# A change to a kernel

A Trainium2 kernel in raw Bass. Each change is traced through the code before it is run; then its result is given, and at the end why.

## The inputs

From the reference program:

~~~python
D_MODEL = 1024
BATCH = 1
SEQ = 256
DEPTH = 4
N_MIXERS = 3
ROPE_THETA = 500000.0
EPS = 1e-6
Q_BLOCK = 128
MASK_VALUE = -1e30
A_HEADS = 8
A_HEAD_DIM = D_MODEL // A_HEADS // 2
A_V_DIM = 2 * A_HEAD_DIM
A_ROT = A_HEAD_DIM // 4
B_HEADS = 16
B_Q_RANK = 384
B_KV_RANK = 256
B_NOPE = 64
B_ROPE = 32
B_V = 64
C_GROUPS = ((128, 1), (512, 4), (2048, 16))
C_HEADS = 16
C_HEAD_DIM = 64
C_ROT = C_HEAD_DIM // 4
C_BLOCK = 64
FFN_DIM = -(-8 * D_MODEL // (3 * 256)) * 256
N_A = (DEPTH + 2) // 3
N_B = (DEPTH + 1) // 3
N_C = DEPTH // 3
DEPTH_2 = 2
POOL_GROUPS = 4
POOL_GROUP_DIM = 64
POOL_WINDOWS = (2, 4, 8, 16)
D_POOL = POOL_GROUPS * POOL_GROUP_DIM
D_CONV = 256
CONV_WIDTH = 31
N_HEADS = 8
N_KV_HEADS = 2
HEAD_DIM = 64
D_ATTN = N_HEADS * HEAD_DIM
D_KV = N_KV_HEADS * HEAD_DIM
IDX_HEADS = 8
IDX_DIM = 64
TOPK_MAX = 256
ROPE_THETA_2 = 10000.0
N_BRANCH = 3
D_IN = sum(IN_SIZES)
D_FF = 2816
FFN_CONV_WIDTH = 3
LN_EPS = 1e-5
DEEPNORM_ALPHA = (2 * DEPTH_2) ** 0.25
def setup_inputs(seed=0):
    out = dict(first_inputs(seed))
    for name, value in second_inputs(seed + 1).items():
        if name != "x":
            out[name + "_2"] = value
    return out
def setup_inputs(seed=0):
    import zlib
    import numpy as np
    out = dict(_drawn_inputs(seed))
    spreads = {}
    factors = {'final_norm': 2.731,
     'a_subln': 2.762,
     'b_q_norm': 8.0,
     'b_kv_norm': 7.553,
     'b_in_2': 5.649,
     'conv_dw_b_2': 8.0,
     'conv_ln_g_2': 8.0,
     'conv_ln_b_2': 21.382,
     'ffn_dw_b_2': 6.285,
     'pool_scale_2': 4.004}
    for name, (base, spread) in spreads.items():
        noise = np.random.default_rng([zlib.crc32(name.encode()), seed]).standard_normal(out[name].shape)
        drawn = base * np.exp(spread * noise) if base else spread * noise
        out[name] = jnp.asarray(drawn.astype(out[name].dtype))
    for name, factor in factors.items():
        out[name] = (out[name] * factor).astype(out[name].dtype)
    return out
~~~

## The kernel

This version passes the check below. Parts that the changes do not touch are left out, as marked.

~~~python
import math
from contextlib import ExitStack
import numpy as np
import concourse.bass as bass
from concourse import mybir
F32 = mybir.dt.float32
F32R = mybir.dt.float32r
I32 = mybir.dt.int32
ALU = mybir.AluOpType
ACT = mybir.ActivationFunctionType
AX = mybir.AxisListType
P = 128
T = 256
NT = T // P
D = 1024
KT = D // P
FFN = 2816
FT = FFN // P
DEPTH, DEPTH_2 = 4, 2
EPS, LN_EPS = 1e-6, 1e-5
ALPHA = (2 * DEPTH_2) ** 0.25
A_HEADS = 8
B_HEADS, B_QR, B_KVR, B_NOPE, B_ROPE, B_V = 16, 384, 256, 64, 32, 64
C_HEADS, C_GROUPS = 16, 3
HD = 64
N_HEADS, N_KV, IDX_HEADS, TOPK = 8, 2, 8, 64
CONV_W, FCW = 31, 3
FF_2 = 2816
POOL_WINDOWS = (2, 4, 8, 16)
FILL, TAKEN, NEG = -3.0e38, float(np.float32(-3.3e38)), -1.0e30
ROTATED_BEFORE_C = 16
SLOTS = 3
UNIT = 2048
BANKS = 8
ROWS = [("attn_norm", 32), ("ffn_norm", 32), ("final_norm", 8), ("a_subln", 2), ("b_q_norm", 3),
# ... lines 36 to 39 left out
Z_POOL, Z_CONV, Z_Q, Z_K, Z_V, Z_QI, Z_KI, Z_WI, Z_GATE = 0, 256, 768, 1280, 1408, 1536, 2048, 2112, 2120
B_ROWS = ([(Z_POOL + P * i, P) for i in range(10)] + [(Z_K, HD), (Z_K + HD, HD)]
          + [(Z_QI + P * i, P) for i in range(4)] + [(Z_KI, HD)] + [(Z_GATE + P * i, P) for i in range(24)])
B_POOL, B_CONV, B_Q, B_K, B_QI, B_KI, B_GATE = 0, 2, 6, 10, 12, 16, 17
def row_starts():
    at, n = {}, 0
    for name, rows in ROWS:
        at[name] = n
        n += rows
    for l in range(DEPTH_2):
        at["b_in", l] = n
        n += len(B_ROWS)
    return at, n
ROW, N_ROWS = row_starts()
ROW_TILES = -(-N_ROWS // P)
class Item:
    def __init__(self, bank, free):
        self.bank, self.free, self.done, self.step_done, self.step_free = bank, free, 0, 0, 0
class Unit:
    def __init__(self, index, loads, span=0, step_done=0):
        self.index, self.loads, self.slot = index, loads, index % SLOTS
        self.span, self.done, self.step_done = span, 0, step_done
    def at(self, i):
        u = Unit(self.index + i * self.span, self.loads)
        u.done = self.done + i * self.step_done
        return u
def build(nc, t, stages=99):
    with ExitStack() as ctx:
        def sb(name, shape, dt=F32, where=None):
            return (where or ctx).enter_context(nc.sbuf_tensor(name, shape, dt))
        def sem(name):
            return ctx.enter_context(nc.semaphore(name))
# ... lines 72 to 81 left out
        tab = sb("tab", [P, 6, T])
        rotm = sb("rotm", [P, 3, P])
# ... lines 84 to 86 left out
        brow = sb("brow", [1, DEPTH_2, 136])
# ... lines 88 to 98 left out
        invf = sb("invf", [P, 1])
# ... lines 100 to 102 left out
        banks = [ctx.enter_context(nc.psum_tensor(f"bank{b}", [P, 512], F32)) for b in range(BANKS)]
        with ExitStack() as area:
            Q = sb("Q", [P, 6144], where=area)
            K = sb("K", [P, 6144], where=area)
            V = sb("V", [P, 6144], where=area)
# ... lines 108 to 110 left out
        with ExitStack() as area:
            G = sb("G", [P, 24 * T], where=area)
            Y = sb("Y", [P, 12 * T], where=area)
# ... lines 114 to 116 left out
            Z = sb("Z", [P, 4352], where=area)
# ... lines 118 to 139 left out
        lamv = K[:, 0:512].rearrange("p (v d) -> p v d", d=HD)
# ... lines 141 to 145 left out
        PADW = 32
# ... lines 147 to 167 left out
        consts_landed = sem("consts_landed")
        consts2_landed = sem("consts2_landed")
        cmask_landed = sem("cmask_landed")
        lam_landed = sem("lam_landed")
# ... lines 172 to 242 left out
        def row_loads(part):
            out = []
            def add(at, src, c0=0, c1=P):
                n, done = src.shape[0], 0
                while done < n:
                    r = at + done
                    m = min(n - done, P - r % P)
                    dst = prow1 if r < P else prow2[:, r // P - 1, :]
                    if (r >= P) == part:
                        out.append((dst[r % P:r % P + m, c0:c1], src[done:done + m, :]))
                    done += m
            for name, rows in ROWS:
                a = t[name]
                if len(a.shape) == 1:
                    a = a.rearrange("(r n) -> r n", n=P)
                elif len(a.shape) == 2:
                    a = a.rearrange("l (r n) -> (l r) n", n=P)
                else:
                    a = a.rearrange("l c (r n) -> (l c r) n", n=P)
                add(ROW[name], a)
            for l in range(DEPTH_2):
                b, at = t["b_in_2"][l], ROW["b_in", l]
                for first, n, col in ((B_POOL, 10, Z_POOL), (B_QI, 4, Z_QI), (B_GATE, 24, Z_GATE)):
                    add(at + first, b[col:col + n * P].rearrange("(r n) -> r n", n=P))
                add(at + B_K, b[Z_K:Z_K + 2 * HD].rearrange("(r n) -> r n", n=P))
                for half in range(2):
                    k0 = Z_K + HD * (1 - half)
                    add(at + B_K + 1, b[k0:k0 + HD].rearrange("(r n) -> r n", n=HD), HD * half, HD * half + HD)
                    add(at + B_KI, b[Z_KI:Z_KI + HD].rearrange("(r n) -> r n", n=HD), HD * half, HD * half + HD)
            return out
        def rows_of(name, l):
            w = t[name] if l is None else t[name][l]
            return w.rearrange("(k p) n -> p k n", p=P)
        def view(width):
            return lambda slot: slot[:, 0:UNIT // width * width].rearrange("p (k n) -> p k n", n=width)
        def block_loads(name, l, n0, width=256, at=0, k=KT):
            w = rows_of(name, l)
            cols = slice(n0, n0 + width) if isinstance(n0, int) else bass.ds(n0, width)
            return [(lambda s, a=a: view(UNIT // k)(s)[:, a:a + k // 2, at:at + width], w[:, a:a + k // 2, cols])
                    for a in (0, k // 2)]
        def deep_loads(name, l, k0, n0=0):
            w = rows_of(name, l)
            return [(lambda s, j=j: view(1024)(s)[:, j, :],
                     w[:, k0 + j, n0:n0 + 1024] if isinstance(k0, int)
                     else w[:, bass.ds(k0 + j, 1), n0:n0 + 1024].rearrange("p k n -> p (k n)")) for j in range(2)]
        def gate_loads(name, l, n0):
            w = rows_of(name, l)
            out = []
            for z in range(2):
                cols = slice(n0 + z * FFN, n0 + z * FFN + P) if isinstance(n0, int) else bass.ds(n0 + z * FFN, P)
                out.append((lambda s, z=z: view(256)(s)[:, :, z * P:(z + 1) * P], w[:, :, cols]))
            return out
        def by_class(x, natural):
            if len(x.shape) == 3:
                return x.rearrange("p m (u c) -> p m c u" if natural else "p m (c u) -> p m c u", c=4)
            return x.rearrange("p (u c) -> p c u" if natural else "p (c u) -> p c u", c=4)
# ... lines 299 to 301 left out
        def _(pe):
# ... lines 303 to 305 left out
            def count(s, n=1):
                tally[s.name] = tally.get(s.name, 0) + n
                return tally[s.name]
            def open_item(bank, released=True):
                if uses[bank]:
                    pe.wait_ge(bank_free[bank], uses[bank])
                uses[bank] += released
                return Item(bank, uses[bank])
            def close(ins, *what):
                n_done[0] += 1
                ins.then_inc(pe_done, 1)
                for w in what:
                    w.done = n_done[0]
            def next_unit(loads):
                u = Unit(total[0], loads)
                total[0] += 1
                units.append(u)
                pe.wait_ge(lo_ready, u.index + 1)
                return u
            def loop_units(loads, n, rounds, per):
                for j in range(n):
                    u = Unit(total[0] + j, lambda r, j=j: loads(r, j), span=n, step_done=per)
                    u.rounds = rounds
                    units.append(u)
                    yield u
            def parts(u, width):
                return view(width)(w_hi[u.slot]), view(width)(w_lo[u.slot])
            def product(out, a, b, first, last):
                for n, (x, y) in enumerate(((a[0], b[0]), (a[0], b[1]), (a[1], b[0]))):
                    mm = nc.tensor.matmul(out, x, y, start=(first and n == 0), stop=(last and n == 2),
                                          skip_group_check=True)
                return mm
            def tiles(outs, w, cols, src, k=KT, gate=None):
                for j in range(k):
                    if gate is not None:
                        pe.wait_ge(h_ready, gate + j + 1)
                    s = [x[:, j, :] for x in src]
                    for m, (o, c) in enumerate(zip(outs, cols)):
                        mm = product(o, [x[:, j, c:c + P] for x in w], s, j == 0 and m == 0, j == k - 1)
                return mm
            def halves(bank):
                return [banks[bank][:, 0:T], banks[bank][:, T:2 * T]]
            def token_major(out, w, cols, tt, k=KT, k0=0, last=True):
                for j in range(k):
                    mm = product(out, [x[:, k0 + j, tt * P:(tt + 1) * P] for x in h], [x[:, j, cols] for x in w],
                                 j == 0, last and j == k - 1)
                return mm
            h = (h_hi, h_lo)
            def stats(bank, col, src, ts):
                for tt in range(NT):
                    for n, j in enumerate(ts):
                        mm = nc.tensor.matmul(banks[bank][:, col + tt:col + tt + 1], src[:, j, tt * P:(tt + 1) * P],
                                              ones[:, 0:1], start=(n == 0), stop=(n == len(ts) - 1))
                return mm
            def spread(bank, at, col):
                for tt in range(NT):
                    mm = nc.tensor.matmul(banks[bank][:, at + tt * P:at + (tt + 1) * P],
                                          rs[:, col + tt:col + tt + 1].to_broadcast([P, P]), ident[:],
                                          start=True, stop=True)
                return mm
# ... lines 366 to 385 left out
            def rows2():
                pe.wait_ge(rows2_landed, 16 * len(row_loads(1)))
                out = []
                for j in range(0, ROW_TILES - 1, 4):
                    r = open_item(j // 4)
                    for jj in range(j, min(j + 4, ROW_TILES - 1)):
                        n = min(P, N_ROWS - (jj + 1) * P)
                        mm = nc.tensor.transpose(banks[r.bank][:, (jj - j) * P:(jj - j) * P + n], prow2[0:n, jj, :],
                                                 ident[0:n, 0:n])
                    close(mm, r)
                    out.append(r)
                items["rows2"] = out
            norm = [None]
            def norm_sums():
                if norm[0]:
                    pe.wait_ge(squares_ready, count(squares_ready, 4))
                    s = open_item(6)
                    close(stats(6, 0, sq, range(KT)), s)
                    items[norm[0]] = [s]
            def norm_spread():
                if norm[0]:
                    pe.wait_ge(rs_ready, count(rs_ready))
                    b = open_item(7)
                    close(spread(7, 0, 0), b)
                    items[norm[0]].append(b)
                    norm[0] = None
            def sums(bank, src, ready):
                x = open_item(bank)
                for j in range(KT):
                    if j % 2 == 0:
                        ready(j // 2)
                    mm = nc.tensor.matmul(banks[bank][:, 0:T], ones[:], src[:, j, :], start=(j == 0), stop=(j == KT - 1))
                close(mm, x)
                return x
            def final():
                x = sums(6, sq, lambda j: pe.wait_ge(squares_ready, count(squares_ready)))
                items["final"] = [x]
            def rotation(r, x, m, n=2 * T, lo=0, hi=P, i=None):
                pe.wait_ge(bank_free[x.bank], x.free if i is None else i * x.step_free + x.free)
                close(nc.tensor.matmul(banks[r.bank][lo:hi, 0:n], rotm[lo:hi, m, lo:hi],
                                       pre[x.pre][lo:hi, 0:n], start=True, stop=True), r)
            def deep(name, l, n_units, src, tag, bank0, ready, looped=False):
# ... lines 428 to 477 left out
            def wo(name, l, tag, bank0, src_items=None):
                base = None if src_items else count(h_ready, 4) - 4
                def ready(n, i):
                    if src_items:
                        x = src_items[n]
                        pe.wait_ge(bank_free[x.bank], x.free)
                    else:
                        pe.wait_ge(h_ready, base + n + 1)
                flat = [x[:].rearrange("p m n -> p (m n)") for x in h]
                deep(name, l, 4, flat, tag, bank0, ready)
# ... lines 488 to 518 left out
                def ready(n, i):
                    pe.wait_ge(hidden_ready, hid0 + 2 * n + 2 if i is None else i * 6 + (hid0 + 2 * n + 2))
                deep(name_down, l, 11, (hid_hi, hid_lo), (tag, "down"), 0, ready, looped=True)
            def transposes(hd, plan, expos):
                pe.wait_ge(probs_ready, count(probs_ready))
                out = []
                for g, moves in enumerate(plan):
                    it = open_item(4 + (hd * len(plan) + g) % 2)
                    for a, b in moves:
                        mm = nc.tensor.transpose(banks[it.bank][:, b:b + P], expos[hd % 3][:, a:a + P], ident[:])
                    close(mm, it)
                    out.append(it)
                return out
            plain = [[(T * tt + kt * P, kt * T + tt * P) for kt in range(2) for tt in range(NT)]]
            def attn_a(i):
# ... lines 534 to 563 left out
                S, TT, O = [], [], []
# ... lines 565 to 605 left out
            def attn_64(tag, heads, score_parts, pv_parts, plan, v_of, masked=True):
                S, TT, O = [], [], []
# ... lines 608 to 637 left out
            def attn_b(i):
# ... lines 639 to 668 left out
                for q in range(4):
# ... lines 670 to 672 left out
                    for m in range(2):
# ... lines 674 to 676 left out
                        for hh in range(2):
                            col = (2 * m + hh) * 96
                            for j in range(3):
                                mm = product(banks[x.bank][0:96, hh * T:(hh + 1) * T], [y[:, j, col:col + 96] for y in w],
                                             [y[:, j, :] for y in h], j == 0, j == 2)
                        close(mm, x, *([u] if m else []))
# ... lines 683 to 689 left out
                for half in range(2):
                    u = next_unit(deep_loads("b_w_kvb", 0, 0, half * 1024))
                    w = parts(u, 1024)
                    for m in range(4):
                        x = open_item(5 + m % 2)
                        for hh in range(2):
                            col = (2 * m + hh) * P
                            for j in range(2):
                                mm = product(halves(x.bank)[hh], [y[:, j, col:col + P] for y in w],
                                             [y[:, 3 + j, :] for y in h], j == 0, j == 1)
                        close(mm, x)
# ... lines 701 to 740 left out
                    def take(bank):
                        pe.wait_ge(bank_free[bank], g * shares[bank] + (uses0[bank] + seen[bank]))
                        seen[bank] += 1
                        x = Item(bank, uses0[bank] + seen[bank])
                        x.step_done, x.step_free = per, shares[bank]
                        return x
# ... lines 747 to 776 left out
                def scores(hd):
                    a = HD * (hd % 2)
                    out = []
                    for tt in range(NT):
                        q0, q1 = tt * P, (tt + 1) * P
                        out.append([(0, T, qT[a:a + HD, hd // 2, q0:q1], kT[a:a + HD, hd // 2, :])]
                                   + [(g * P + P, g * P + 2 * P, qT[a:a + HD, 8 * g + hd // 2, q0:q1],
                                       kT[a:a + HD, 8 * g + hd // 2, q0:q1]) for g in (1, 2)])
                    return out
# ... lines 786 to 788 left out
            def ln(tag, source):
                at = 0 if source and source[0].bank else 4
                if source:
                    m = sums(at, xT, lambda j: pe.wait_ge(bank_free[source[j].bank], source[j].free))
                else:
                    m = sums(at, xT, lambda j: pe.wait_ge(y_ready, 2 * j + 2))
                v = sums(at + 1, sq, lambda j: pe.wait_ge(squares_ready, count(squares_ready)))
                count(ln_ready, KT)
                items[tag] = m, v
            def mix(l):
                gate = count(h_ready, KT) - KT
                it, us = {}, []
                def pair(loads, bank, first=False, cols=(0, P)):
                    u = next_unit(loads)
                    x = open_item(bank)
                    close(tiles(halves(bank)[:len(cols)], parts(u, 256), cols, h, gate=gate if first else None), x, u)
                    us.append(u)
                    return x
                wz = rows_of("w_in_2", l)
                def twice(col, width):
                    return [(lambda s, z=z: view(256)(s)[:, :, width * z:width * (z + 1)], wz[:, :, col:col + width])
                            for z in range(2)]
                it["pool"] = pair(block_loads("w_in_2", l, Z_POOL), 0, first=True)
# ... lines 812 to 817 left out
                for n, (loads, cols) in enumerate(plan):
# ... lines 819 to 821 left out
                    if n:
                        r = open_item(4 + (n - 1) % 2)
                        rotation(r, xs[n - 1], 2, n=T if n == 1 else 2 * T)
                        rr.append(r)
                u = next_unit([(lambda s: view(256)(s)[:, :, 0:P], wz[:, :, Z_V:Z_V + P]),
                               (lambda s: view(256)(s)[:, :, P:P + 8], wz[:, :, Z_WI:Z_WI + 8])])
                v = open_item(2)
                for tt in range(NT):
                    o = banks[2][:, tt * 136:(tt + 1) * 136]
                    token_major(o, parts(u, 256), slice(0, 136), tt, last=False)
                    mm = nc.tensor.matmul(o, ones[0:1, :], brow[0:1, l, :], start=False, stop=True, skip_group_check=True)
                close(mm, v, u)
                us.append(u)
# ... lines 835 to 896 left out
                def flat(*xs):
                    return [x[:].rearrange("p m n -> p (m n)") for x in xs]
# ... lines 899 to 902 left out
                O = items[tag, "O"]
# ... lines 904 to 927 left out
                elif kind == "rms":
                    norm[0] = arg
                elif kind == "A":
                    attn_a(arg)
                elif kind == "B":
                    attn_b(arg)
                elif kind == "C":
                    attn_c(arg)
                elif kind == "ffn":
                    ffn("f_w_gu", "f_w_out", arg, ("ffn", arg))
                    last_add[0] = (("ffn", arg), "down")
                elif kind == "rows2":
                    rows2()
                elif kind == "final":
                    final()
                elif kind in ("ln", "ln_last"):
                    ln(arg, None if arg[0] == "ln_in_g_2" else items[last_add[0]])
                elif kind == "mix":
                    mix(arg)
                    last_add[0] = (("m", arg), "wo")
                elif kind == "ffn2":
                    ffn("w_up_2", "w_down_2", arg, ("ffn2", arg))
                    last_add[0] = (("ffn2", arg), "down")
                elif kind == "end":
                    end()
        @block.sync
        def _(sp):
            sp.dma_start(xrows, t["x"][0].rearrange("(t p) n -> p t n", p=P)).then_inc(x_landed, 16)
            def load(u, loads):
                for dst, src in loads:
                    sp.dma_start(dst(raw[u.slot]), src).then_inc(landed[u.slot], 16)
            n = 0
            while n < len(units):
                u = units[n]
                if n == 1:
                    sp.wait_ge(rows_landed, 16 * len(row_loads(0)))
                if not u.span:
                    if u.index >= SLOTS:
                        sp.wait_ge(lo_ready, u.index + 1 - SLOTS)
                    load(u, u.loads)
                    n += 1
                    continue
                body = units[n:n + u.span]
                first, last = u.rounds
                with sp.Fori(first, last) as i:
                    for b in body:
                        sp.wait_ge(lo_ready, i * b.span + (b.index + 1 - SLOTS))
                        load(b, b.loads(i))
                n += len(body)
            out = t["out"][0].rearrange("(t p) n -> p t n", p=P)
            for g in range(2):
                for x in items["end"][2 * g:2 * g + 2]:
                    sp.wait_ge(bank_free[x.bank], x.free)
                sp.dma_start(out[:, :, 512 * g:512 * (g + 1)], xrows[:, :, 512 * g:512 * (g + 1)]).then_inc(out_stored, 16)
            sp.wait_ge(out_stored, 32)
        @block.gpsimd
        def _(pool):
            gp = nc.gpsimd
            gp.memset(ones[:], 1.0).then_inc(ident_ready, 1)
            gp.memset(ident[:], 0.0).then_inc(ident_ready, 1)
            pool.wait_ge(ident_ready, 2)
            gp.affine_select(out=ident[:], in_=ident[:], compare_op=ALU.not_equal, fill=1.0, base=0,
                             pattern=[[-1, P]], channel_multiplier=1).then_inc(ident_ready, 1)
            for n in range(3):
                gp.memset(idle[:, n:n + 1], 0.0).then_inc(hidden_ready, 1)
            seen_m, seen_b, tiles_before = 0, 0, 0
            def split_hidden():
                def step(j, at, n, i=None):
                    k = tiles_before + n + 1
                    pool.wait_ge(product_ready, k if i is None else i * 3 + k)
                    gp.tensor_copy(hid_hi[:, at], hT[:, j, :]).then_inc(hid_step, 1)
                    pool.wait_ge(hid_step, k if i is None else i * 3 + k)
                    gp.tensor_tensor(hid_lo[:, at], hT[:, j, :], hid_hi[:, at].bitcast(F32),
                                     ALU.subtract).then_inc(hidden_ready, 1)
# ... lines 1002 to 1007 left out
            for kind, arg in phases():
                if kind == "B":
                    seen_b += 1
                    pool.wait_ge(kr_ready, seen_b)
                    gp.tensor_copy(kT[64:96, 0:B_HEADS, :],
                                   kr[64:96, :].unsqueeze(1).to_broadcast([32, B_HEADS, T])).then_inc(kr_spread, 1)
                if kind == "second":
                    pool.wait_ge(area_free, 1)
                    gp.memset(poolw[:], 0.0).then_inc(poolw_zeroed, 1)
# ... lines 1017 to 1057 left out
        def _(act):
            tally = {}
            fn = nc.scalar.activation
            def count(s, n=1):
                tally[s.name] = tally.get(s.name, 0) + n
                return tally[s.name]
            def done(x, i=None):
                act.wait_ge(pe_done, x.done if i is None else i * x.step_done + x.done)
            def freed(x):
                act.wait_ge(bank_free[x.bank], x.free)
            def free(ins, x):
                ins.then_inc(bank_free[x.bank], 1)
            def round_unit(slot, nth, i=None, step=0):
                act.wait_ge(landed[slot], 32 * nth if i is None else i * (32 * step) + 32 * nth)
                nc.scalar.copy(w_hi[slot][:], raw[slot][:]).then_inc(hi_ready, 1)
            def refill(u, i=None):
                if i is None and u.index + SLOTS >= total[0]:
                    return
                done(u, i)
                round_unit(u.slot, u.index // SLOTS + 2, i, u.span // SLOTS)
            late = []
            def refills(tag, hold=False):
                head, loop, tail = items[tag, "units"]
                if hold:
                    late.append((tail or head)[-1])
                    head, tail = (head, tail[:-1]) if tail else (head[:-1], tail)
                for u in head:
                    refill(u)
                if loop and loop[-1].at(2).index + SLOTS < total[0]:
                    with act.Fori(1, 3) as i:
                        for u in loop:
                            refill(u, i)
                elif loop:
                    for u in [u.at(i) for i in (1, 2) for u in loop]:
                        refill(u)
                for u in tail:
                    refill(u)
            for dst, src in row_loads(0):
                act.dma_start(dst, src).then_inc(rows_landed, 16)
            round_unit(0, 1)
            for dst, name in ((tab, "c_tab"), (rotm, "c_rotm"), (invf, "c_invf")):
                act.dma_start(dst[:], t[name]).then_inc(consts_landed, 16)
            for n, name in enumerate(("a_lambda_q1", "a_lambda_k1", "a_lambda_q2", "a_lambda_k2")):
                for l in range(2):
                    act.dma_start(lamv[:, 2 * n + l, :], t[name][l:l + 1, :].to_broadcast([P, HD])).then_inc(lam_landed, 16)
            for (a, b, col) in ((0, P, Z_V), (P, P + 8, Z_WI)):
                act.dma_start(brow[0:1, :, a:b], t["b_in_2"][:, col:col + b - a].unsqueeze(0)).then_inc(consts_landed, 16)
            def second():
                act.wait_ge(angles_ready, 2)
                fn(tabd[:, 1, :], red, ACT.Sin)
                fn(tabd[:, 0, :], scr, ACT.Sin, scale=-1.0, bias=eps[:, 2:3]).then_inc(sines_ready, 1)
            def rms(source, at, ordered):
                freed(items["start"][1])
                for j, x in enumerate(source):
                    freed(x)
                    for k in (2 * j, 2 * j + 1):
                        fn(ordered(h_hi[:, k, :], False), ordered(xT[:, k, :], True), ACT.Identity,
                           scale=pcol[:, at + k:at + k + 1], bias=eps[:, 3:4]).then_inc(hi_part, 1)
                for j in range(4):
                    s = slice(2 * j, 2 * j + 2)
                    fn(ordered(sq[:, s, :], False), ordered(xT[:, s, :], True), ACT.Square).then_inc(squares_ready, 1)
                if late:
                    refill(late.pop())
                else:
                    round_unit(1, 1)
                    round_unit(2, 1)
            def norm_deviation():
                deviation(items[norm[0]][0], ((0, 2, D),))
            def whole_deviation(x, n, e, out):
                done(x)
                free(fn(out, banks[x.bank][:, 0:T], ACT.Sqrt, scale=1.0 / n, bias=eps[:, e:e + 1]), x)
            def deviation(s, spans, e=0):
                done(s)
                for a, b, n in spans:
                    ins = fn(std[:, a:b], banks[s.bank][:, a:b], ACT.Sqrt, scale=1.0 / n, bias=eps[:, e:e + 1])
                free(ins, s)
            norm = [None]
            def round_parts(n, width, scaled=None):
                for k in range(n):
                    if scaled:
                        freed(scaled[k])
                    else:
                        act.wait_ge(to_split, count(to_split))
                    s = slice(width * k, width * (k + 1))
                    nc.scalar.copy(h_hi[:, s, :], hT[:, s, :]).then_inc(hi_part, 1)
            def pair_of(x):
                return banks[x.bank][:].rearrange("p (m n) -> p m n", m=2)
            def attn_a(i):
# ... lines 1146 to 1165 left out
                S, TT, O = items[i, "S"], items[i, "T"], items[i, "O"]
# ... lines 1167 to 1189 left out
            def probs_t(hd, TT):
                if hd >= 2:
                    act.wait_ge(pe_done, TT[hd - 2][-1].used)
                for g, it in enumerate(TT[hd]):
                    done(it)
                    free(nc.scalar.copy(expoT[hd % 2][:, 512 * g:512 * (g + 1)], banks[it.bank][:]), it)
            def attn_64(tag, heads, masked, dst=None, natural=lambda x: x):
                S, TT, O = items[tag, "S"], items[tag, "T"], items[tag, "O"]
# ... lines 1198 to 1219 left out
            def like(b, out):
                return b if len(out.shape) == 3 else b.rearrange("p m (c u) -> p m c u", c=4)
# ... lines 1222 to 1257 left out
            def attn_c(i):
# ... lines 1259 to 1277 left out
                act.dma_start(cmask, t["c_cmask"]).then_inc(cmask_landed, 16)
                act.dma_start(pos_i, t["positions_2"].to_broadcast([P, T])).then_inc(pos_landed, 16)
                attn_64(i, C_HEADS, True, natural=lambda x: x.rearrange("p m (u c) -> p m c u", c=4))
                refills((i, "wo"), True)
            def ffn(tag, before):
                head, body, tail = items[tag, "up"]
                def step(j, n, u, x, i=None):
                    refill(u, i)
                    act.wait_ge(bank_free[x.bank], x.free if i is None else i + x.free)
                    fn(pre[j][:, 0:T], pre[j][:, 0:T], ACT.Silu).then_inc(gate_ready, 1)
# ... lines 1288 to 1308 left out
                def offset(dst, k):
                    act.wait_ge(ln_ready, ready + k + 1)
                    return fn(dst[:, k, :], hT[:, k, :], ACT.Identity, bias=pcol[:, at + k:at + k + 1])
# ... lines 1312 to 1318 left out
            def mix(l):
# ... lines 1320 to 1322 left out
                def offset(dst, x, row, tiles=2, func=ACT.Identity):
                    done(x)
                    for m in range(tiles):
                        ins = fn(dst(m), banks[x.bank][:, m * T:(m + 1) * T], func, bias=pcol[:, b0 + row + m:b0 + row + m + 1])
                    free(ins, x)
                    refill(next(us))
# ... lines 1329 to 1346 left out
                with act.Fori(0, 4) as i:
                    for n, (u, x) in enumerate(it["gates"]):
                        done(x, i)
                        for m in range(2):
                            ins = fn(gates[:, bass.ds(i * 6 + (2 * n + m), 1), :], banks[x.bank][:, m * T:(m + 1) * T].unsqueeze(1),
                                     ACT.Sigmoid, bias=pcol[:, bass.ds(i * 6 + (b0 + B_GATE + 2 * n + m), 1)])
                        free(ins, x)
# ... lines 1354 to 1372 left out
            def ffn2(tag, l, before):
                head, body, tail = items[tag, "up"]
                w, b = ROW["ffn_dw_w_2"] + l * FCW * 44 + 2 * 44, ROW["ffn_dw_b_2"] + l * 44
                def step(n, j, u, x, i=None):
                    def col(at):
                        return pcol[:, at:at + 1] if i is None else pcol[:, bass.ds(i * 3 + at, 1)]
                    k = before + n + 1
                    act.wait_ge(hidden_ready, k if i is None else i * 3 + k)
                    done(x, i)
                    for m, tile in ((0, 0), (1, 22)):
                        ins = fn(pre[j][:, m * T:(m + 1) * T], banks[x.bank][:, m * T:(m + 1) * T], ACT.Identity,
                                 scale=col(w + tile + n), bias=col(b + tile + n))
                    ins.then_inc(taps_started, 1)
                    refill(u, i)
# ... lines 1387 to 1398 left out
            for kind, arg in phases():
                if kind == "lambda":
                    act.wait_ge(lam_sums, 1)
                    fn(lame[:], lams[:], ACT.Exp).then_inc(lam_exps, 1)
                elif kind == "second":
                    second()
                elif kind == "rms":
                    c = arg[1] == "attn_norm" and arg[0] % 3 == 2
# ... lines 1407 to 1429 left out
        def _(dve):
# ... lines 1431 to 1434 left out
            def count(s, n=1):
                tally[s.name] = tally.get(s.name, 0) + n
                return tally[s.name]
            def done(x, i=None):
                dve.wait_ge(pe_done, x.done if i is None else i * x.step_done + x.done)
            def freed(x, i=None):
                dve.wait_ge(bank_free[x.bank], x.free if i is None else i * x.step_free + x.free)
            def free(ins, x):
                ins.then_inc(bank_free[x.bank], 1)
            def link(ins, behind=0):
                steps[0] += 1
                ins.then_inc(dve_step, 1)
                if steps[0] > behind:
                    dve.wait_ge(dve_step, steps[0] - behind)
            def rest(slot, nth, i=None, step=0):
                dve.wait_ge(hi_ready, nth if i is None else i * step + nth)
                v_.tensor_tensor(w_lo[slot][:], raw[slot][:], w_hi[slot][:].bitcast(F32), ALU.subtract).then_inc(lo_ready, 1)
            def refill(u, i=None):
                if i is None and u.index + SLOTS >= total[0]:
                    return
                rest(u.slot, u.index + SLOTS + 1, i, u.span)
# ... lines 1456 to 1467 left out
                elif loop:
                    for u in [u.at(i) for i in (1, 2) for u in loop]:
                        refill(u)
                for u in tail:
                    refill(u)
            def start():
                v_.memset(eps[:, 0:1], EPS)
                v_.memset(eps[:, 1:2], LN_EPS)
                v_.memset(eps[:, 3:4], 0.0)
                link(v_.memset(eps[:, 2:3], math.pi / 2))
                xs, r = items["start"]
                for j, x in enumerate(xs):
                    done(x)
                    free(v_.tensor_copy(xT[:, 2 * j:2 * j + 2, :], banks[x.bank][:].rearrange("p (m n) -> p m n", m=2)), x)
                done(r)
                free(v_.tensor_copy(pcol[:, 0:P], banks[r.bank][:, 0:P]), r)
                freed(r)
                for b in (5, 6):
                    x = items["idle", b]
                    done(x)
                    free(v_.tensor_copy(rot[b - 5][:, 0:P], banks[b][:, 0:P]), x)
                rest(0, 1)
            def lambdas():
                dve.wait_ge(lam_landed, 16 * 8)
                for n in range(2):
                    ins = v_.tensor_tensor(lamp[:, 2 * n:2 * n + 2, :], lamv[:, 4 * n:4 * n + 2, :],
                                           lamv[:, 4 * n + 2:4 * n + 4, :], ALU.mult)
                link(ins)
                v_.tensor_reduce(lams[:], lamp[:], AX.X, ALU.add).then_inc(lam_sums, 1)
                dve.wait_ge(lam_exps, 1)
                link(v_.tensor_tensor(neglam[:], lame[:, 2:4], lame[:, 0:2], ALU.subtract))
                for l in range(2):
                    v_.tensor_scalar(neglam[:, l:l + 1], neglam[:, l:l + 1], -lambda_init(3 * l), None, ALU.add)
                    ins = v_.tensor_scalar(subg[:, l:l + 1], pcol[:, ROW["a_subln"] + l:ROW["a_subln"] + l + 1],
                                           1.0 - lambda_init(3 * l), None, ALU.mult)
                link(ins)
                dve.wait_ge(consts_landed, 16 * 5)
            def second():
                dve.wait_ge(pos_landed, 16)
                v_.tensor_copy(ang, pos_i).then_inc(area_free, 1)
                dve.wait_ge(area_free, 1)
                link(v_.tensor_scalar(ang, ang, invf[:, 0:1], None, ALU.mult))
                link(v_.tensor_scalar(turns, ang, 1.0 / (2 * math.pi), MAGIC, ALU.mult, ALU.add))
                link(v_.tensor_scalar(turns, turns, -MAGIC, None, ALU.add))
                for part in TWO_PI:
                    link(v_.scalar_tensor_tensor(ang, turns, -part, ang, ALU.mult, ALU.add))
                link(v_.tensor_scalar(red, ang, PI_IN, -PI_IN, ALU.min, ALU.max))
                v_.tensor_scalar(turns, red, -1.0, None, ALU.mult).then_inc(angles_ready, 1)
                dve.wait_ge(angles_ready, 1)
                v_.tensor_tensor(scr, turns, red, ALU.max).then_inc(angles_ready, 1)
            def rows2():
                dve.wait_ge(sines_ready, 1)
                dve.wait_ge(consts2_landed, 16)
                for n, x in enumerate(items["rows2"]):
                    done(x)
                    w = min(512, N_ROWS - P - 512 * n)
                    free(v_.tensor_copy(pcol[:, P + 512 * n:P + 512 * n + w], banks[x.bank][:, 0:w]), x)
                for x in items["rows2"]:
                    freed(x)
            def split_rest(n, width, k):
                dve.wait_ge(hi_part, count(hi_part))
                s = slice(width * k, width * (k + 1))
                v_.tensor_tensor(h_lo[:, s, :], hT[:, s, :], h_hi[:, s, :].bitcast(F32), ALU.subtract).then_inc(h_ready, 1)
            def add_pair(j):
                if source[0]:
                    x, xs = source[0][j], xT[:, 2 * j:2 * j + 2, :]
                    done(x)
                    b = banks[x.bank][:].rearrange("p (m n) -> p m n", m=2)
                    if source[1] is None:
                        free(v_.tensor_tensor(xs, xs, b, ALU.add), x)
                    else:
                        free(v_.scalar_tensor_tensor(xs, xs, source[1], b, ALU.mult, ALU.add), x)
            def rms(tag, at, kind):
                ordered = by_class if kind == "C" else lambda x, natural: x
# ... lines 1542 to 1557 left out
            def deviations():
                freed(items[norm[0]][0])
                v_.reciprocal(rs[:, 0:2], std[:, 0:2]).then_inc(rs_ready, 1)
            def spread_out(dst, table=None):
                b = items[norm[0]][1]
                done(b)
                r = banks[b.bank][:, 0:T]
                if table is None:
                    free(v_.tensor_copy(dst, r), b)
                else:
                    free(v_.tensor_tensor(dst, table, r.unsqueeze(1).to_broadcast([P, 2, T]), ALU.mult), b)
                freed(b)
            def final():
                for j in range(4):
                    add_pair(j)
                if late:
                    refill(late.pop())
                x = items["final"][0]
                freed(x)
                link(v_.reciprocal(hT[:, 7, :], hT[:, 6, :]))
                at = ROW["final_norm"]
                for k in range(KT):
                    v_.scalar_tensor_tensor(xT[:, k, :], xT[:, k, :], pcol[:, at + k:at + k + 1], hT[:, 7, :],
                                            ALU.mult, ALU.mult).then_inc(y_ready, 1)
            def rotate(n, x, r, dst, cos, sin, i=None, lo=0, hi=P, tiles=2, ready=rot_ready):
# ... lines 1583 to 1585 left out
                def wide(tb):
                    return tb[lo:hi, :].unsqueeze(1).to_broadcast(shape)
                p3 = pre[x.pre][lo:hi, 0:w].rearrange("p (m n) -> p m n", m=tiles)
                r3 = rot[n % 2][lo:hi, 0:w].rearrange("p (m n) -> p m n", m=tiles)
# ... lines 1590 to 1594 left out
            def attn_a(i):
# ... lines 1596 to 1598 left out
                for n, u in enumerate(us):
                    refill(u)
                    if n == 1:
                        spread_out(hT[:, 0:2, :], tab[:, 0:2, :])
                    if 1 <= n <= 8:
                        rotate(n, xs[n - 1], rr[n - 1], qT[:, 2 * n - 2:2 * n, :], hT[:, 0, :], hT[:, 1, :])
                S = items[i, "S"]
# ... lines 1606 to 1642 left out
            def attn_64(tag, heads, mask=None, dst=None, scale=None, natural=lambda x: x):
                S, TT, O = items[tag, "S"], items[tag, "T"], items[tag, "O"]
# ... lines 1645 to 1688 left out
            def attn_b(i):
# ... lines 1690 to 1693 left out
                for n, x in enumerate(items[i, "raw"]):
                    done(x)
                    if n < 2:
                        free(v_.tensor_tensor(latT[:, 2 * n:2 * n + 2, :], banks[x.bank][:].rearrange("p (m n) -> p m n", m=2),
                                              hT[:, 7, :].unsqueeze(1).to_broadcast([P, 2, T]), ALU.mult), x)
                        if n == 1:
                            refill(us[1])
# ... lines 1701 to 1715 left out
                refill(us[2])
                rotate(0, items[i, "raw"][2], items[i, "krot"], kr[64:96, :].unsqueeze(1), tab[:, 2, :], tab[:, 3, :],
                       lo=64, hi=96, tiles=1, ready=kr_ready)
                for n, (x, r) in enumerate(zip(items[i, "qk"], items[i, "rot"])):
                    if n % 2 == 0:
                        if n:
                            refill(us[2 + n // 2])
                    rotate(n + 1, x, r, qT[0:96, 2 * n:2 * n + 2, :], tab[:, 2, :], tab[:, 3, :], hi=96)
                for u in us[6:9]:
                    refill(u)
# ... lines 1726 to 1728 left out
            def attn_c(i):
                us, xs, rr = items[i, "units"], items[i, "qk"], items[i, "rot"]
                deviations()
                spread_out(hT[:, 0:2, :], tab[:, 4:6, :])
                with dve.Fori(0, C_GROUPS) as g:
                    for n, u in enumerate(us):
# ... lines 1735 to 1743 left out
            def ffn(tag, before):
                head, body, tail = items[tag, "up"]
                g0 = count(gate_ready, FT) - FT
                def step(j, n, u, x, i=None):
                    done(x, i)
                    free(v_.tensor_tensor(pre[j].rearrange("p (m n) -> p m n", m=2),
                                          banks[x.bank][:].rearrange("p (m n) -> p m n", m=2),
                                          hT[:, 4, :].unsqueeze(1).to_broadcast([P, 2, T]), ALU.mult), x)
                    refill(u, i)
                    k = g0 + n + 1
                    dve.wait_ge(gate_ready, k if i is None else i * 3 + k)
                    k = before + n + 1
                    dve.wait_ge(hidden_ready, k if i is None else i * 3 + k)
                    v_.tensor_tensor(hT[:, j, :], pre[j][:, T:2 * T], pre[j][:, 0:T], ALU.mult).then_inc(product_ready, 1)
# ... lines 1758 to 1768 left out
            def ln(tag, last):
# ... lines 1770 to 1773 left out
                for j in range(4):
                    xs = xT[:, 2 * j:2 * j + 2, :]
                    ins = v_.scalar_tensor_tensor(xs, banks[m.bank][:, 0:T].unsqueeze(1).to_broadcast([P, 2, T]), -1.0 / D,
                                                  xs, ALU.mult, ALU.add)
                    if j < 3:
# ... lines 1779 to 1796 left out
            def mix(l):
# ... lines 1798 to 1829 left out
                for u in us[0:4]:
                    refill(u)
                dsts = (kidT.unsqueeze(1), qiT[:, 0:2, :], qiT[:, 2:4, :], kdT, qD[:, 0:2, :], qD[:, 2:4, :])
                for n, (x, r, dst) in enumerate(zip(it["qk"], it["rot"], dsts)):
                    refill(us[4 + n])
# ... lines 1835 to 1849 left out
                def topk():
                    for tt in range(NT):
                        dve.wait_ge(score_masked, count(score_masked))
                        src = score[:, tt, :]
                        for _ in range(TOPK // 8):
                            link(v_.max(m8[:], src))
                            link(v_.match_replace(work[:, tt, :], m8[:], src, TAKEN))
                            src = work[:, tt, :]
                            yield
                        link(v_.tensor_scalar(src, src, TAKEN, 1.0, ALU.is_equal, ALU.subtract))
                        v_.tensor_scalar(src, src, -NEG, None, ALU.mult).then_inc(picked, 1)
                        yield
# ... lines 1862 to 1886 left out
                done(m_)
                v_.tensor_tensor(conv_y[:], conv_y[:], banks[m_.bank][:, 0:T].unsqueeze(1).to_broadcast([P, 2, T]),
                                 ALU.add).then_inc(centred, 1)
                freed(v)
# ... lines 1891 to 1925 left out
            def ffn2(tag, l, before):
# ... lines 1927 to 1931 left out
                def step(n, j, u, x, i=None):
                    def col(at):
                        return pcol[:, at:at + 1] if i is None else pcol[:, bass.ds(i * 3 + at, 1)]
                    if i is not None or n:
# ... lines 1936 to 1939 left out
                    for m, tile in ((0, 0), (1, 22)):
                        o, b = pre[j][:, m * T:(m + 1) * T], banks[x.bank][:, m * T:(m + 1) * T]
                        v_.scalar_tensor_tensor(o[:, 1:], b[:, :T - 1], col(w + 44 + tile + n), o[:, 1:], ALU.mult,
                                                ALU.add).then_inc(dve_step, 1)
                    for m, tile in ((0, 0), (1, 22)):
                        o, b = pre[j][:, m * T:(m + 1) * T], banks[x.bank][:, m * T:(m + 1) * T]
                        at = chain0 + 2 * n + m + 1
                        dve.wait_ge(dve_step, at if i is None else i * 6 + at)
                        ins = v_.scalar_tensor_tensor(o[:, 2:], b[:, :T - 2], col(w + tile + n), o[:, 2:], ALU.mult, ALU.add)
                    free(ins, x)
                    refill(u, i)
                def make(j, n, i):
                    at = g0 + n + 1
                    dve.wait_ge(gate_ready, at if i is None else i * 3 + at)
                    at = before + n + 1
                    dve.wait_ge(hidden_ready, at if i is None else i * 3 + at)
                    v_.tensor_tensor(hT[:, j, :], pre[j][:, 0:T], pre[j][:, T:2 * T], ALU.mult).then_inc(product_ready, 1)
# ... lines 1957 to 1968 left out
            for kind, arg in phases():
                if kind == "start":
                    start()
                elif kind == "lambda":
                    lambdas()
                elif kind == "second":
                    second()
                elif kind == "rms":
                    c = "ABC"[arg[0] % 3] if arg[1] == "attn_norm" else None
# ... lines 1978 to 2006 left out
def lambda_init(i):
    return 0.8 - 0.6 * math.exp(-0.3 * i)
TWO_PI = (6.28125, float(np.float32(0.0019340515136718750)),
          2 * math.pi - 6.28125 - float(np.float32(0.0019340515136718750)))
MAGIC = 12582912.0
PI_IN = 3.1415925
def constants():
    f = np.float32
    def rope(rot_dim):
        pos = np.arange(T, dtype=f)
        inv = (f(500000.0) ** (-np.arange(0, rot_dim, 2, dtype=f) / f(rot_dim))).astype(f)
        ang = (pos[:, None] * inv[None, :]).astype(f)
        return np.cos(ang).astype(f), np.sin(ang).astype(f)
    def tables(cos, sin, starts, rows):
        r = cos.shape[1]
        c, s = np.ones((P, T), f), np.zeros((P, T), f)
        for a in starts:
            for z in range(2):
                c[a + z * r:a + (z + 1) * r] = cos.T
                s[a + z * r:a + (z + 1) * r] = sin.T
        return c, s
    def swap(starts, r):
        w = np.zeros((P, P), f)
        for a in starts:
            for d in range(r):
                w[a + r + d, a + d] = -1.0
                w[a + d, a + r + d] = 1.0
        return w
    ca, sa = tables(*rope(16), (0, 64), P)
    cb, sb_ = tables(*rope(32), (64,), P)
    order = np.arange(T).reshape(T // 4, 4).T.reshape(T)
    tab = np.stack([ca, sa, cb, sb_, ca[:, order], sa[:, order]], 1)
    rotm = np.stack([swap((0, 64), 8), swap((64,), 16), swap((0, 64), 32)], 1)
    cmask = np.empty((P, NT, 4 * P), f)
    for tt in range(NT):
# ... lines 2042 to 2046 left out
    for g, win in enumerate(POOL_WINDOWS):
        cnt[HD * (g % 2):HD * (g % 2) + HD, g // 2] = 1.0 / np.minimum(np.arange(T) + 1, win)
    invf = f(10000.0) ** (-np.arange(32, dtype=f) / f(32))
    return {"c_tab": tab, "c_rotm": rotm, "c_cmask": cmask.reshape(P, NT * 4 * P), "c_inv_cnt": cnt,
            "c_invf": np.tile(invf.astype(f), 4)[:, None]}
_INS = ["x", "attn_norm", "ffn_norm", "final_norm", "a_w_qkv", "a_lambda_q1", "a_lambda_k1", "a_lambda_q2",
        "a_lambda_k2", "a_subln", "a_w_o", "b_w_a", "b_q_norm", "b_kv_norm", "b_w_qb", "b_w_kvb", "b_w_o",
        "c_w_qkv", "c_w_o", "f_w_gu", "f_w_out", "positions_2", "ln_in_g_2", "ln_in_b_2", "w_in_2", "b_in_2",
        "pool_w_2", "pool_scale_2", "w_pool_out_2", "conv_dw_w_2", "conv_dw_b_2", "conv_ln_g_2", "conv_ln_b_2",
        "w_conv_out_2", "w_attn_out_2", "w_o_2", "ln1_g_2", "ln1_b_2", "w_up_2", "ffn_dw_w_2", "ffn_dw_b_2",
        "w_down_2", "ln2_g_2", "ln2_b_2"]
def kernel(**inputs):
# ... lines 2059 to 2062 left out
    for name, a in [*((n, inputs[n]) for n in _INS), *constants().items()]:
        a = np.ascontiguousarray(a)
        arrays[f"in_{name}"] = a
        t[name] = nc.dram_tensor(f"in_{name}", a.shape, mybir.dt.from_np(a.dtype), kind="ExternalInput").ap()
    t["out"] = nc.dram_tensor("out", (1, T, D), F32, kind="ExternalOutput").ap()
# ... lines 2068 to 2071 left out
~~~

## The check

Each version is built for the chip and then run in the instruction-level simulator with its race detector on. The run must end, and the outputs must be finite and agree with the reference within bounds. A version can fail by a data race, a semaphore race, a deadlock, NaN or inf, wrong values, a read of memory that it has not written, or a refusal by the build. The simulator fills memory that was never written with NaN and refuses most reads of bytes that still belong to an earlier tile.

## Change 1, to the kernel above

~~~diff
--- before.py
+++ after.py
@@ -961,6 +961,14 @@
                 u = units[n]
                 if n == 1:
                     sp.wait_ge(rows_landed, 16 * len(row_loads(0)))
+                    for dst, name in ((tab, "c_tab"), (rotm, "c_rotm"), (invf, "c_invf")):
+                        sp.dma_start(dst[:], t[name]).then_inc(consts_landed, 16)
+                    for v, name in enumerate(("a_lambda_q1", "a_lambda_k1", "a_lambda_q2", "a_lambda_k2")):
+                        for l in range(2):
+                            sp.dma_start(lamv[:, 2 * v + l, :], t[name][l:l + 1, :].to_broadcast([P, HD])).then_inc(lam_landed, 16)
+                if n == 2:
+                    for (a, b, col) in ((0, P, Z_V), (P, P + 8, Z_WI)):
+                        sp.dma_start(brow[0:1, :, a:b], t["b_in_2"][:, col:col + b - a].unsqueeze(0)).then_inc(consts_landed, 16)
                 if not u.span:
                     if u.index >= SLOTS:
                         sp.wait_ge(lo_ready, u.index + 1 - SLOTS)
@@ -1095,13 +1103,6 @@
             for dst, src in row_loads(0):
                 act.dma_start(dst, src).then_inc(rows_landed, 16)
             round_unit(0, 1)
-            for dst, name in ((tab, "c_tab"), (rotm, "c_rotm"), (invf, "c_invf")):
-                act.dma_start(dst[:], t[name]).then_inc(consts_landed, 16)
-            for n, name in enumerate(("a_lambda_q1", "a_lambda_k1", "a_lambda_q2", "a_lambda_k2")):
-                for l in range(2):
-                    act.dma_start(lamv[:, 2 * n + l, :], t[name][l:l + 1, :].to_broadcast([P, HD])).then_inc(lam_landed, 16)
-            for (a, b, col) in ((0, P, Z_V), (P, P + 8, Z_WI)):
-                act.dma_start(brow[0:1, :, a:b], t["b_in_2"][:, col:col + b - a].unsqueeze(0)).then_inc(consts_landed, 16)
             def second():
                 act.wait_ge(angles_ready, 2)
                 fn(tabd[:, 1, :], red, ACT.Sin)
@@ -1501,8 +1502,9 @@
                     ins = v_.tensor_scalar(subg[:, l:l + 1], pcol[:, ROW["a_subln"] + l:ROW["a_subln"] + l + 1],
                                            1.0 - lambda_init(3 * l), None, ALU.mult)
                 link(ins)
+                dve.wait_ge(consts_landed, 16 * 3)
+            def second():
                 dve.wait_ge(consts_landed, 16 * 5)
-            def second():
                 dve.wait_ge(pos_landed, 16)
                 v_.tensor_copy(ang, pos_i).then_inc(area_free, 1)
                 dve.wait_ge(area_free, 1)
~~~

### Trace

1. The hunks, in order.
 - Hunk 1, `sync` block: at `n == 1`, after the `rows_landed` wait, three loads go to `tab`, `rotm`, `invf` on `consts_landed`, and eight loads go to `lamv` on `lam_landed`. At `n == 2`, two loads go to `brow` on `consts_landed`.
 - Hunk 2, scalar block: the same 13 loads are removed from after `round_unit(0, 1)`.
 - Hunk 3, vector block: the closing wait of `lambdas()` drops from `16 * 5` to `16 * 3`, and `second()` opens with `wait_ge(consts_landed, 16 * 5)`.
 Tensors, shapes and semaphore names stay as they were. No space grows.

2. Hunk 1, Python names. The walk uses `n` as its unit index. The inserted loops use `dst, name`, `v, name`, `l`, and `a, b, col`, so `n` is not overwritten. The old scalar loop used `n` in `lamv[:, 2 * n + l, :]`, and the new one uses `2 * v + l`: v=0 gives 0,1; v=1 gives 2,3; v=3 gives 6,7. The same eight rows are filled. `lambdas()` reads `lamv[:, 0:2]`, `2:4`, `4:6` and `6:8`, all covered. `load` has its own local `dst`. This closes.

3. Hunk 1, are both conditions reached? First trip: n=0 loads unit 0. If units 0, 1 and 2 have span 0, n goes 0, 1, 2. The scalar engine's first `rms` runs `round_unit(1, 1)` and `round_unit(2, 1)` with plain counts, and the `attn_a` lines in the vector block walk `us` with plain `refill(u)`. Both fit units without a span. The body of `attn_a` is partly left out, and nothing printed contradicts this. Each block therefore runs once: `consts_landed` gets 3·16 + 2·16 = 80 and `lam_landed` gets 8·16 = 128.

4. Hunk 1, can the move hang? The sync engine waits for `rows_landed` at n=1. The scalar engine issues `row_loads(0)` before its own first wait in `round_unit(0, 1)`, which needs `landed[0]` ≥ 32. Unit 0's two loads went out at n=0. So neither engine waits for the other in a cycle. The vector engine's `lam_landed` ≥ 128 needs loads that follow only the `rows_landed` wait. At n=1 and n=2 `u.index >= SLOTS` is false, so `brow` is issued without any refill wait. At n=3 `lo_ready` ≥ 1 is needed, but the constants are already issued. No hang follows.

5. Hunk 1, legality. These are plain copies without a cast from the SP queue. The Trainium skill's DMA page gives transposes and plain copies to SP and ACT alike. The `to_broadcast` source repeats a row, and the same page allows a source to repeat. The destinations name each element once.

6. Hunk 2, waits that went with the removed block. None stood inside it. `round_unit(0, 1)` on the scalar engine depends on `landed`, not on the constants. `lamv` lies in `K[:, 0:512]`; the only printed reader is `lambdas()` behind `lam_landed` ≥ 128, which is the full total of eight loads. With every increment required, no partial mix can satisfy it. That semaphore closes.

7. Hunk 3, `lambdas()`: `dve.wait_ge(consts_landed, 16 * 3)`. The question is which increments can bring the value to 48. The intended ones are the three 16s of `tab`, `rotm` and `invf`. The sync engine goes on after issuing them: eight `lamv` loads, unit 1's loads, then at n=2 the two `brow` loads, also `.then_inc(consts_landed, 16)`. Between the `invf` issue and the first `brow` issue there is no wait on `consts_landed`, on `lam_landed` or on anything the vector engine signals after its 48 wait. Both groups can be in flight together.

8. Does the queue order close that? The Trainium skill's DMA page says that completion is not FIFO per issuing engine, and that each completion is counted in up to 16 pieces by engines that finish independently. It describes this case too: two DMAs in flight on one semaphore let a lower threshold pass before the earlier one has landed. With numbers: `tab` 16 and `rotm` at 0, `invf` 16, both `brow` loads 32 gives 64, past 48, while `rotm` is still in flight. Also 10 from `tab`, 6 from `rotm`, 16 from `invf` and 16 from one `brow` load gives 48, with neither big table complete. `tab` is 128·6·256·4 = 786,432 bytes, and each `brow` row pair is tiny, so the small loads can well finish first.

9. Does another wait on the vector engine cover it? Before that line `lambdas()` waits for `lam_landed` ≥ 128. Those eight loads are issued after `tab` and before `brow`, but their landing says nothing of `tab`, `rotm` or `invf` by the same rule. Could something hold the `brow` issue until the 48 wait is past? The n=2 block precedes the `lo_ready` test and that test is skipped for index 2. So nothing does. The wait at 48 can be met by different sets of increments.

10. Consequence for memory. The next consumers are `tab[:, 0:2, :]` in `spread_out`, and `rotm` in the tensor engine's `rotation`, which carries no constant wait of its own in the printed lines. Where the 48 was met early, these read bytes a DMA may still be writing, a data race behind the same fault.

11. Hunk 3, `second()`. The wait for 80 needs all five loads, so it is exact. `invf` is read only after it. `brow` is read by `mix` on the tensor engine; the order from the vector engine's `second()` to that read runs through `sines_ready` and later signals, and `phases` is left out. In the old version the wait of 80 stood in `lambdas()`, which is earlier. The printed `rows2()` on the vector engine waits for `sines_ready`, which depends on `angles_ready`, set in `second()` after the 80; the later `pcol` and `ln` work feeds the `mix` matmuls through `h_ready`. This closes as far as the lines show.

12. Weighing. Moving the loads is sound for names, issue order, legality and progress. The split threshold is not: the 48 in `lambdas()` stands on a semaphore that two further unordered DMAs increment, without a fence between the groups. That ambiguity exists on the program's ordering alone, and a race detector meets it at the wait or at the `brow` increments, ahead of any table read. The table-read race of step 10 ranks second. The forecast is a semaphore race on `consts_landed`.

Verdict before the run: it fails with a semaphore race (chance of passing: 7 in 100).

### Result

The version passed the check.

## Why change 1 passed

A near version deadlocked:

~~~text
DeadlockException: Deadlock detected!
simulate(): machine quiescent with 37 timeline(s) still parked — deadlock:
  core 0 I-12294: parked on SemWait { wait: SyncWait { sync_type: semaphore, id: 113, ant_name: Some("lo_ready"), wait_mode: sem_ge_imm, wait_value: Some(3), wait_reg: None }, receive_overhead_ns: 0 }
  core 0 I-13683: parked on SemWait { wait: SyncWait { sync_type: semaphore, id: 146, ant_name: Some("product_ready"), wait_mode: sem_ge_imm, wait_value: Some(1), wait_reg: None }, receive_overhead_ns: 35 }
[cut]
~~~

From that version to this one:

~~~diff
--- before.py
+++ after.py
@@ -964,7 +964,7 @@
                     for dst, name in ((tab, "c_tab"), (rotm, "c_rotm"), (invf, "c_invf")):
                         sp.dma_start(dst[:], t[name]).then_inc(consts_landed, 16)
-                    for n, name in enumerate(("a_lambda_q1", "a_lambda_k1", "a_lambda_q2", "a_lambda_k2")):
+                    for v, name in enumerate(("a_lambda_q1", "a_lambda_k1", "a_lambda_q2", "a_lambda_k2")):
                         for l in range(2):
-                            sp.dma_start(lamv[:, 2 * n + l, :], t[name][l:l + 1, :].to_broadcast([P, HD])).then_inc(lam_landed, 16)
+                            sp.dma_start(lamv[:, 2 * v + l, :], t[name][l:l + 1, :].to_broadcast([P, HD])).then_inc(lam_landed, 16)
                 if n == 2:
                     for (a, b, col) in ((0, P, Z_V), (P, P + 8, Z_WI)):
~~~

The easiest break is the loop variable. `while n < len(units)` uses `n` as its unit index, and the code for `n == 1` now sits inside that walk. `for v, name in enumerate(...)` with `2 * v + l` leaves `n` at 1, so `n += 1` reaches 2. Unit 2 is loaded and the `if n == 2:` block issues `brow`.

In the near version `n` leaves that loop as 3. Unit 1, already fetched as `u`, is loaded, and `n` becomes 4. Units 2 and 3 and both `brow` loads are skipped. The sync engine's refill of index 5 then waits for `lo_ready` 3, the printed value. `product_ready` 1 is downstream.

The second risk is `wait_ge(consts_landed, 16 * 3)`. `lambdas()` first runs `dve.wait_ge(lam_landed, 16 * 8)`. The eight `lamv` loads follow `tab`, `rotm` and `invf` on one queue. By the Trainium skill's DMA page a 128-partition copy uses 16 engines, and each engine's increment lands after all its earlier writes. The full 128 therefore implies the three constants landed. No run shown isolates this point: the near version never issues `brow`. That the chip carries these shapes unchanged was not run.

The trace in hindsight. Step 9 went wrong: "their landing says nothing of `tab`, `rotm` or `invf` by the same rule". The page's warning that completion is not FIFO gives a later copy on fewer engines as its case. Here `lamv[:, 2 * v + l, :]` and its source have an outer dimension of 128, as do `tab`, `rotm` and `invf`, so k is 16 for all. Strongly ordered increments in ring order then make `lam_landed` 128 cover the earlier loads on every engine. The printed issue order and the wait at the head of `lambdas()` showed this.

Step 7 asked only what holds back `brow`, and step 8's partial sums (64 and 48) ignore the 128 wait that precedes them. `brow`'s outer non-1 dimension is 2, so 14 of each 16 increments come at once. Step 10's table race falls with step 9, and the passing version does not have it on this reading. Step 12 repeats the fault: it says the 48 stands "without a fence between the groups", but the full `lam_landed` wait just before it already guarantees the three constants. Step 2 rightly closed the name risk.

To carry over. When a threshold on a shared DMA semaphore is split, check which full waits precede it and whether those later copies, on the same queue, use all the engines of the earlier ones; and when code moves into an index-driven loop, check that no inner loop rebinds the index.
